# A change to a kernel

A Trainium2 kernel in raw Bass. Each change is traced through the code before it is run; then its result is given, and at the end why.

## The inputs

From the reference program:

~~~python
D_MODEL = 1024
BATCH = 1
SEQ = 512
DEPTH = 1
DEC_BATCH = 8
DEC_SEQ = 1
PAST_LEN = 2048
PAGE_SIZE = 128
N_META = 16
M_HEADS = 4
M_DK = D_MODEL // (2 * M_HEADS)
M_DV = D_MODEL // (2 * M_HEADS)
M_WIDTH = M_HEADS * M_DV
M_CHUNK = 64
A_HD = 64
A_HEADS = D_MODEL // (2 * A_HD)
A_KV_HEADS = 2
A_GROUP = A_HEADS // A_KV_HEADS
A_WIDTH = A_HEADS * A_HD
WINDOW = 128
A_BLOCK = 128
MIX_WIDTH = M_WIDTH + A_WIDTH
REL_BUCKETS = 32
REL_MAX_DIST = 128
N_EXPERTS = 32
TOP_K = 4
D_FF = D_MODEL
SWIGLU_LIMIT = 7.0
SWIGLU_ALPHA = 1.702
MOE_BLOCK = 256
DN_ALPHA = (2.0 * DEPTH) ** 0.25
DN_BETA = (8.0 * DEPTH) ** -0.25
LN_EPS = 1e-5
IN_WIDTHS = (M_HEADS * M_DK, M_HEADS * M_DK, M_WIDTH, M_WIDTH, M_HEADS, M_HEADS,
             A_WIDTH, A_KV_HEADS * A_HD, A_KV_HEADS * A_HD)
N_IN = sum(IN_WIDTHS)
F32 = jnp.float32
kernel_name = 'hymba_mlstm_swa_moe_decode_step'
~~~

The reference program's inputs, by name, type and shape:

~~~text
x_prompt: float32 [1, 512, 1024]
x_sample: float32 [8, 1, 1024]
cache_swa_k: float32 [1, 8, 128, 2, 64]
cache_swa_v: float32 [1, 8, 128, 2, 64]
state_mlstm_C: float32 [1, 8, 4, 128, 128]
state_mlstm_n: float32 [1, 8, 4, 128]
state_mlstm_m: float32 [1, 8, 4]
meta_tokens: float32 [16, 1024]
rel_bias: float32 [32, 8]
w_in: float32 [1, 1024, 2824]
b_igate: float32 [1, 4]
b_fgate: float32 [1, 4]
attn_sinks: float32 [1, 8]
g_mlstm_out: float32 [1, 512]
g_attn_out: float32 [1, 512]
w_out: float32 [1, 1024, 1024]
ln1_g: float32 [1, 1024]
ln1_b: float32 [1, 1024]
w_router: float32 [1, 1024, 32]
b_router: float32 [1, 32]
w_moe1: float32 [1, 32, 1024, 2048]
b_moe1: float32 [1, 32, 2048]
w_moe2: float32 [1, 32, 1024, 1024]
b_moe2: float32 [1, 32, 1024]
ln2_g: float32 [1, 1024]
ln2_b: float32 [1, 1024]
~~~

## The kernel

This version passes the check below. Parts that the changes do not touch are left out, as marked.

~~~python
from contextlib import ExitStack
import numpy as np
import concourse.bass as bass
from concourse import mybir
ALU = mybir.AluOpType
ACT = mybir.ActivationFunctionType
F32 = mybir.dt.float32
I32 = mybir.dt.int32
U32 = mybir.dt.uint32
AX = mybir.AxisListType.X
P = 128
D = 1024
KT = D // P
SEQ, NS, NM = 512, 8, 16
NT = SEQ // P
# ... lines 16 to 21 left out
E, TOPK = 32, 4
GROUPS = (4, 2, 3, 2, 3, 2, 3, 2)
ROUND = len(GROUPS)
# ... lines 25 to 32 left out
AHEAD = E
# ... lines 34 to 44 left out
LISTG = 20
# ... lines 46 to 69 left out
    for tt in range(NT + 1):
# ... lines 71 to 91 left out
UNIT_BANK = [u % BANKS_A if u < EARLY_UNITS else 6 + (u - EARLY_UNITS) % 2 for u in range(len(PLAN))]
# ... lines 93 to 104 left out
        return max(unit_index(kind, c, tt) for tt in range(NT + 1)) + 1
# ... lines 106 to 115 left out
    use = sum(g < len(XBUF[b]) and XBUF[b][g] == XBUF[a % ROUND][g] for b in range(a % ROUND + 1))
    per = XUSE[XBUF[a % ROUND][g]]
    return j * (16 * per) + 16 * (per * (a // ROUND) + use)
PRIME = 2
def scattered_before(j, a, g):
    use = sum(g < GROUPS[i] for i in range(a)) if a >= 0 else -(g < GROUPS[a])
    return j * (16 * YUSE[g]) + 16 * (PRIME + use)
class Chain:
    def __init__(self, eng, sem):
        self.eng, self.sem, self.count, self.base, self.start, self.per_round = eng, sem, {}, {}, {}, {}
    def __call__(self, ins, sem=None, wait=True):
        s = self.sem if sem is None else sem
# ... lines 128 to 143 left out
def decoder_layer(nc, x_prompt, x_sample, cache_k, cache_v, st_C, st_n, st_m, meta, rel_bias, w_in, b_ig, b_fg,
# ... lines 145 to 149 left out
    table = nc.dram_tensor("token_lists", (E, 32, LISTG, 4), F32).ap()
# ... lines 151 to 158 left out
    with ctx:
        def sb(name, n, dt=F32):
            return ctx.enter_context(nc.sbuf_tensor(name, [P, n], dt))
        def sem(name):
            return ctx.enter_context(nc.semaphore(name))
        ring = ctx.enter_context(nc.sbuf_tensor("ring", [P, RING, 2048], F32))
        X = ctx.enter_context(nc.sbuf_tensor("X", [P, NT + 1, D], F32))
# ... lines 166 to 173 left out
        cst = ctx.enter_context(nc.sbuf_tensor("cst", [P, 4, P], F32))
        ident, strict, causal, ones = (cst[:, i, :] for i in range(4))
# ... lines 176 to 238 left out
        keyr, keyg, hot = (vf[0:E, 704 + E * i:704 + E * (i + 1)] for i in range(3))
        keyc0, keyc, rankc = (vf[0:E, 800 + i:801 + i] for i in range(3))
# ... lines 241 to 245 left out
        x1T = vf[:, 1472:2496].rearrange("p (k n) -> p k n", k=KT)
# ... lines 247 to 295 left out
        tokid = sml(5)
        cadd, prime = sml(2), sml(4 * PRIME, 1)
        lists = [sml(2 * n).bitcast(I32).rearrange("p (g c) -> p g c", c=2) for n in GROUPS[0:4]]
        raw = [sml(4 * n).rearrange("p (g w) -> p g w", w=4) for n in GROUPS[0:4]]
        lists, raw = ([v[a % 4][:, 0:GROUPS[a], :] for a in range(ROUND)] for v in (lists, raw))
        cntf = sml(32)
        ovf, cum, key, rank, cap, capq = (sml(32, 1) for _ in range(6))
        tabf = knf[0:1, 1024 + 2 * OVER * E:1024 + 2 * OVER * E + 2 * (AHEAD + OVER)].rearrange("p (c j) -> p c j", c=2)
        tabi = ctx.enter_context(nc.sbuf_tensor("tabi", [1, 2 * (AHEAD + OVER) + 1], I32))
        tab = tabi[:, 0:2 * (AHEAD + OVER)].rearrange("p (c j) -> p c j", c=2)
        n_extra = tabi[0:1, 2 * (AHEAD + OVER):2 * (AHEAD + OVER) + 1]
        PS = ctx.enter_context(nc.psum_tensor("PS", [P, 8, 512], F32))
        def bank(i):
            return PS[:, i, :]
        def heads(b0):
            return PS[:, b0:b0 + 2, :].rearrange("p b (h c) -> p (b h) c", c=256)[:, :, 0:DV + 1]
# ... lines 312 to 315 left out
        unit_mm, unit_act, unit_dve, dve_chain, act_chain = (sem(n) for n in ("unit_mm", "unit_act", "unit_dve", "dve_chain", "act_chain"))
# ... lines 317 to 325 left out
        ln_pow, x1_done, x1_mm, x1_cp = (sem(n) for n in ("ln_pow", "x1_done", "x1_mm", "x1_cp"))
        lg_mm, lg_done, iota_done, top_done = (sem(n) for n in ("lg_mm", "lg_done", "iota_done", "top_done"))
        gexp_done, sel_ready, rank_mm, order_ready, extra_ready = (sem(n) for n in ("gexp_done", "sel_ready", "rank_mm", "order_ready", "extra_ready"))
        place_ready, table_set, table_out, idx_ready = (sem(n) for n in ("place_ready", "table_set", "table_out", "idx_ready"))
        count_mm, order_hot, order_mm = (sem(n) for n in ("count_mm", "order_hot", "order_mm"))
        list_in = [sem("list_in0"), sem("list_in1")]
# ... lines 332 to 338 left out
        s_abc, s_scaled, gt_ready = sem("s_abc"), sem("s_scaled"), sem("gt_ready")
# ... lines 340 to 346 left out
        def landed_w2(j, a, c):
            return j * 8 * ROUND + (BEFORE[W2[a % 2][c]] + 16 * (a // 2 + 1))
        @block.sync
        def _(sp):
            for tt in range(NT):
                sp.dma_start(X[:, tt, :], xp[:, tt, :]).then_inc(x_in[tt], 16)
            sp.wait_ge(zeroed, 1)
            sp.dma_start(X[0:NS, NT, :], x_sample.rearrange("b o d -> (b o) d")).then_inc(x_in[NT], 16)
            sp.dma_start(X[META:SM, NT, :], meta).then_inc(x_in[NT], 16)
            for s, (kind, col) in enumerate(CHUNKS):
# ... lines 357 to 360 left out
                else:
                    first = 2 * (s - 7)
                    for m in range(2):
                        for kv in range(2):
                            a = col + HD * (first + m + G * kv)
# ... lines 366 to 371 left out
            def load_chunk(e, c, s):
                if c < 8:
                    sp.dma_start(slot(s), w1[0, bass.ds(e, 1), P * c:P * c + P, :].rearrange(
                        "e p n -> p (e n)")).then_inc(slot_in[s], 16)
                else:
                    d = c - 8
                    sp.dma_start(rowpair(s), w2[0, bass.ds(e, 1), 2 * P * d:2 * P * d + 2 * P, :].rearrange(
                        "e (p k) n -> p (e k) n", k=2)).then_inc(slot_in[s], 16)
            def load_bias(e):
                sp.dma_start(b1q[0:P:32, :], b1[0, bass.ds(e, 1), :].rearrange("e (t n) -> t (e n)", t=4)).then_inc(b1_in, 16)
# ... lines 382 to 389 left out
            for c in range(6, 12):
                load_chunk(0, c, (W1 + W2[0])[c])
            load_bias(0)
            sp.wait_ge(op_mm, 1 + 2 * NT)
            for c in range(2, 6):
# ... lines 395 to 404 stand in the diff
            load_list(0, 0, 0)
            sp.wait_ge(order_ready, 1)
            load_list(expert_at(1), 1, 1)
            def first_used(j, a, k):
                b = a % ROUND
                if k == 7:
                    sp.wait_ge(l1_mm, first_group(j, a + 1))
                elif k >= EARLY[b]:
                    sp.wait_ge(chunk_used, j * (10 * ROUND) + (10 * a + k + 1))
                else:
                    sp.wait_ge(chunk_used, j * (10 * ROUND) + (10 * a - 2 + k))
                sp.sem_inc(steps, 1)
            def second_used(j, a, c):
                if c == 3:
                    sp.wait_ge(l2_mm, first_group(j, a + 1))
                else:
                    sp.wait_ge(chunk_used, j * (10 * ROUND) + (10 * a + 8 + EARLY[(a + 1) % ROUND] + c))
                sp.sem_inc(steps, 1)
            def expert_loads(j, a):
                n = j * ROUND + a
                left = E - 1 - n if isinstance(n, int) else ROUND
                if left >= 1:
                    e1 = expert_at(n + 1)
                    for k in range(EARLY[a], 8):
                        first_used(j, a, k)
                        load_chunk(e1, k, W1[k])
                        if k == EARLY[a]:
# ... lines 432 to 437 left out
                            if left >= 3:
                                sp.wait_ge(y_done, first_group(j, a) + 2)
                                sp.sem_inc(steps, 1)
                                load_list(expert_at(n + 3), (a + 3) % ROUND, a + 3)
                if left >= 2:
                    e2 = expert_at(n + 2)
                    for k in range(EARLY[(a + 1) % ROUND]):
# ... lines 445 to 458 left out
            for a in range(ROUND):
                expert_loads(0, a)
            with sp.Fori(1, ROUNDS - 1) as j:
                for a in range(ROUND):
                    expert_loads(j, a)
            for a in range(ROUND):
# ... lines 465 to 467 left out
            with sp.Fori(0, OVER) as q:
                with sp.If(q < n_over):
                    sp.wait_ge(y_done, q * 4 + (PER * ROUNDS + 2))
                    sp.sem_inc(steps, 1)
                    sp.wait_ge(idx_ready, q + AHEAD)
                    sp.sem_inc(steps, 1)
                    e = expert_at(q + AHEAD)
                    load_list(e, 0, 0, sp.value_load(tab[0:1, 1, bass.ds(q + AHEAD, 1)], min_val=0, max_val=LISTG - 4))
# ... lines 476 to 482 left out
            for b in range(4):
                sp.wait_ge(y_out[b], n_over * 16 + 16 * (ROUNDS * YUSE[b] + PRIME))
# ... lines 485 to 504 left out
        def _(pool):
# ... lines 506 to 508 left out
            for i in range(4 * PRIME):
                dma(prime[0:1, i:i + 1], consts[0:1, 0:1]).then_inc(y_out[i % 4], 16)
            pool.wait_ge(zeroed, 3)
            dma(table.rearrange("e i g w -> i e (g w)"),
                blank.rearrange("p g w -> p (g w)").unsqueeze(1).to_broadcast([32, E, 4 * LISTG])).then_inc(table_set, 16)
            dma(rel_c, rel_consts).then_inc(rel_in, 16)
            dma(relt, rel_bias).then_inc(rel_in, 16)
            with nc.allow_non_contiguous_dma(reason="a few small columns"):
# ... lines 517 to 521 left out
                dma(sinkb, bass.AP(sinks.tensor, 0, [[0, P], [1, HA]])).then_inc(gb_in, 16)
                for kv in range(2):
                    for b in range(NS):
                        r0 = 32 * kv + G * b
                        dma(sks[r0:r0 + G, 0:1], bass.AP(sinks.tensor, G * kv, [[1, G], [1, 1]])).then_inc(gb_in, 16)
# ... lines 527 to 536 left out
            dma(band_dram, bass.AP(relx.tensor, relx.offset + P - 1, [list(relx.ap[0]), [-1, P], [1, 2 * P]])).then_inc(relw_out, 16)
# ... lines 538 to 556 left out
            for b in range(NS):
                Cb = Cst[:, H * b:H * b + H, :]
                nc.gpsimd.tensor_tensor(Cb, Cb, abc[:, b, :].unsqueeze(2).to_broadcast([P, H, DV]),
# ... lines 560 to 563 left out
            dma(br, bass.AP(b_router.tensor, 0, [[0, P], [1, E]])).then_inc(router_in, 16)
# ... lines 565 to 571 left out
            dma(lng, bass.AP(ln1_g.tensor, 0, [[0, P], [1, D]])).then_inc(ln_in, 16)
            dma(lnb, bass.AP(ln1_b.tensor, 0, [[0, P], [1, D]])).then_inc(ln_in, 16)
            link(nc.gpsimd.memset(powc, -0.5), wait=False)
            nc.gpsimd.iota(iota, [[1, E]], base=0, channel_multiplier=0, allow_small_or_imprecise_dtypes=True)
            nc.gpsimd.iota(tokid, [[P, NT + 1]], base=0, channel_multiplier=1,
# ... lines 577 to 589 left out
            def keep_rows(i):
# ... lines 591 to 593 left out
                dma(x1_dram[P * tt:P * tt + r, :], X[0:r, tt, :]).then_inc(x1_out, 16)
            def list_tokens(i):
                tt = TILES[i]
                r = NS if small(tt) else P
                pool.wait_ge(place_ready, i + 1)
# ... lines 599 to 612 left out
            dma(lng, bass.AP(ln2_g.tensor, 0, [[0, P], [1, D]])).then_inc(ln_in, 16)
            dma(lnb, bass.AP(ln2_b.tensor, 0, [[0, P], [1, D]])).then_inc(ln_in, 16)
# ... lines 615 to 662 left out
        def _(act):
            link = Chain(act, act_chain)
            def empty(kind, a, b):
# ... lines 666 to 670 left out
                src = bank(UNIT_BANK[u])
# ... lines 672 to 792 left out
            def weighted(group, a, g, free):
                act.wait_ge(l2_mm, group + (g + 1))
                act.wait_ge(y_out[g], free)
                nc.scalar.mul(ysb[g], bank(BANK0[a] + g)[:, 0:256], raw[a][:, g, 2:3]).then_inc(y_done, 1)
# ... lines 797 to 810 left out
            for tt in range(NT + 1):
                r = NS if small(tt) else P
                act.wait_ge(y_ready, tt + 1)
                act.dma_start(y_dram[P * tt:P * tt + r, :], X[0:r, tt, :]).then_inc(y_set, 16)
# ... lines 815 to 833 left out
        def _(pe):
            mm, tr = nc.tensor.matmul, nc.tensor.transpose
# ... lines 836 to 839 left out
            def unit(kind, a, b):
# ... lines 841 to 893 left out
                elif kind == "kaT":
                    if a == 0:
                        emptied_unit("kv", 0, NT)
                    for t in range(NT) if a == 0 else [NT]:
                        o = P * t if a == 0 else 0
                        ins = tr(dst[:, o:o + rows_of(t)], kva[0:rows_of(t), t, 0:P], ident[0:rows_of(t), 0:rows_of(t)])
                elif kind == "qs":
                    for h in range(H):
                        ins = tr(dst[0:NS, P * h:P * h + P], qmT[:, h, SEQ:SEQ + NS], ident)
                elif kind == "st":
                    for n in range(NT):
                        ins = mm(dst[:, P * n:P * n + P], kmT[:, a, P * n:P * n + P], qmT[:, a, P * n:P * n + P],
                                 start=True, stop=True)
                elif kind == "am":
                    pe.wait_ge(s_sel, 1)
                    ins = mm(dst[:, 0:NS * H], ones[0:NS, :], Asel.rearrange("p b h -> p (b h)"), start=True, stop=True)
                elif kind == "sk":
# ... lines 911 to 913 left out
                    for b4 in range(4):
                        ins = tr(dst[:, P * b4:P * b4 + P], cK[:, 4 * a + b4, :], ident)
                elif kind == "ss":
# ... lines 917 to 919 left out
                    for b8 in range(NS):
                        ins = mm(dst[:, G * b8:G * b8 + G], KTs[HD * a:HD * a + HD, b8, :],
                                 qaS[HD * a:HD * a + HD, :, b8], start=True, stop=True)
                elif kind == "sc":
                    emptied_unit("ss", 0, 0)
                    emptied_unit("ss", 1, 0)
                    ins = tr(dst[0:64, 0:P], STs, ident)
                elif kind == "sp":
                    pe.wait_ge(s_pn, 1)
                    ins = tr(dst[:, 0:64], SEx, ident[0:64, 0:64])
                elif kind == "so":
                    emptied_unit("sp", 0, 0)
                    pe.wait_ge(cv_in, 16)
                    for kv in range(2):
                        for b8 in range(NS):
                            o = 32 * kv + G * b8
                            ins = mm(dst[0:HD, o:o + G], cV[:, b8, HD * kv:HD * kv + HD], PTs[:, o:o + G], start=True, stop=True)
                elif kind == "nt":
                    pe.wait_ge(s_num, NS)
                    for h in range(H):
                        ins = tr(dst[0:NS, DV * h:DV * h + DV], NUMS[:, :, h], ident)
                elif kind == "sot":
                    emptied_unit("so", 0, 0)
                    for h in range(HA):
                        o = 32 * (h // G) + h % G
                        ins = tr(dst[0:NS, HD * h:HD * h + HD], OTs[:, o:o + 29:G], ident[0:HD, 0:HD])
                ins.then_inc(unit_mm, 1)
            def units_until(first, *key):
                last = unit_index(*key)
                for kind, a, b, who in PLAN[first:last + 1]:
# ... lines 950 to 954 left out
            mm(bank(7)[0:HA, 0:RELW], relt, rel_c[:, 0:RELW], start=True, stop=True).then_inc(rel_mm, 1)
# ... lines 956 to 960 left out
            def new_state(n, k_rows, wv):
                pe.wait_ge(wv_ready, n)
                for h in range(H):
                    ins = mm(heads(4)[:, h, :], k_rows[:, DV * h:DV * h + DV], wv[:, h, :], start=True, stop=True)
                ins.then_inc(state_mm, 1)
            def prompt_chunk(n):
# ... lines 967 to 970 left out
                for h in range(H):
                    mm(heads(0)[:, h, :], qmT[:, h, P * n:P * n + P], CT[:, h, :], start=True, stop=True)
                for h in range(H):
                    ins = mm(heads(2)[:, h, :], Pm[:, h, n, :], vaug[:, n, :].rearrange("p (h c) -> p h c", h=H)[:, h, :],
# ... lines 975 to 977 left out
            def sample_outer(b):
                pe.wait_ge(chunk_read, b // 2 + 1)
                pe.wait_ge(s_vm, b + 1)
                for h in range(H):
                    mm(bank(b % 2)[:, DV * h:DV * h + DV], vms[b % 2][:, DV * h:DV * h + DV], kn[0:NS, NT, DV * h:DV * h + DV],
                       start=True, stop=True)
                mm(bank(2 + b % 2), ident[0:NS, b:b + 1].to_broadcast([NS, P]), qs, start=True, stop=True).then_inc(s_outer, 1)
# ... lines 985 to 1006 left out
            for h in range(H):
                tr(bank(0)[:, DV * h:DV * h + DV], CT[:, h, 0:DV], ident)
            tr(bank(1)[0:H, 0:P], CT[:, :, DV], ident).then_inc(fin_mm, 1)
# ... lines 1010 to 1014 left out
            def scores(i):
# ... lines 1016 to 1018 left out
                for h in range(4 * half, 4 * half + 4):
# ... lines 1020 to 1022 left out
                    if n == 0:
                        mm(dst[:, 0:SM], q, kaT[pr, SEQ:COLS], start=True, stop=True)
                        ins = mm(dst[:, P:2 * P], q, kaT[pr, 0:P], start=True, stop=True)
                    else:
                        ins = mm(dst, q, kaT[pr, P * (n - 1):P * (n + 1)], start=True, stop=True)
                ins.then_inc(at_mm, 1)
            def turn_weights(i):
# ... lines 1030 to 1033 left out
                for h in range(4 * half, 4 * half + 4):
                    for kb in range(2):
                        m = 2 * h + kb
                        w = SM if n == 0 and kb == 0 else P
                        ins = tr(bank(4 + m // 4)[0:w, P * (m % 4):P * (m % 4) + P], Ssb[:, h, P * kb:P * kb + w], ident)
                ins.then_inc(at_tr, 1)
            def weighted_values(i):
# ... lines 1041 to 1043 left out
                for h in range(4 * half, 4 * half + 4):
# ... lines 1045 to 1047 left out
                    mm(dst, PTa[0:k0, 2 * h, :], prev, start=True, stop=False)
                    ins = mm(dst, PTa[:, 2 * h + 1, :], kva[:, n, v], start=False, stop=True)
# ... lines 1050 to 1060 left out
            def turn_rows(i):
# ... lines 1062 to 1068 left out
                for k in range(KT):
                    ins = tr(bank(k // 4)[:, P * (k % 4):P * (k % 4) + r], mix[0:r, tt, P * k:P * k + P], ident[0:r, 0:r])
                ins.then_inc(mt_mm, 1)
            def project(i, half):
# ... lines 1073 to 1077 left out
                if small(TILES[i]):
                    for k in range(KT):
                        if k % 2 == 0:
                            pe.wait_ge(slot_in[(s0 + k // 2) % STREAM], streamed(s0 + k // 2))
                        for t in range(4):
                            ins = mm(bank(2)[32 * t:32 * t + NS, 0:256], mixT[i % 2][:, k, 0:NS],
                                     rowpair((s0 + k // 2) % STREAM)[:, k % 2, 256 * t:256 * t + 256],
                                     start=(k == 0), stop=(k == KT - 1))
                else:
                    for k in range(KT):
                        ins = mm(bank(2 + 2 * (i % 2) + half), mixT[i % 2][:, k, :],
                                 rowpair((s0 + k // 2) % STREAM)[:, k % 2, 512 * half:512 * half + 512],
                                 start=(k == 0), stop=(k == KT - 1))
                ins.then_inc(op_mm, 1)
            def turn_x1(i):
# ... lines 1093 to 1117 stand in the diff
                mm(bank(7)[0:r, 0:E], strict[:, 0:r], SEL[:, i, :], start=(i == 0), stop=True).then_inc(rank_mm, 1)
            turn_rows(0)
            project(0, 0)
# ... lines 1121 to 1132 stand in the diff
            logits(NT)
# ... lines 1134 to 1146 stand in the diff
                r = NS if small(tt) else P
                if tt >= 2:
                    pe.wait_ge(y_ready, tt - 1)
                for half in range(2):
                    ins = mm(bank(4 * (tt % 2) + half)[0:r, :], GTT[:, P * tt:P * tt + r], b2sb[:, 512 * half:512 * half + 512],
                             start=True, stop=True)
                ins.then_inc(b2_mm, 1)
            def turn_tokens(count, a, landed):
                pe.wait_ge(idx_ready, count + 1)
                for g in range(GROUPS[a]):
                    i = XBUF[a][g]
                    pe.wait_ge(xg_in[i], landed[g])
                    for u in range(2):
                        o = 256 * (g % 2) + P * u
                        ins = tr(bank(6 + g // 2)[:, o:o + P], xg[i][:, P * u:P * u + P], ident)
                    if g % 2 == 1 or g == GROUPS[a] - 1:
                        ins.then_inc(xt_mm, 1)
            def first_product(a, k, s, arrived):
                pe.wait_ge(slot_in[s], arrived)
                for g in range(GROUPS[a]):
                    for t in range(4):
                        ins = mm(bank(BANK0[a] + g)[32 * t:32 * t + 32, :],
# ... lines 1169 to 1174 left out
            def turn_activations(group, g):
# ... lines 1176 to 1178 left out
                for u in range(2):
                    ins = tr(bank(6 + g % 2)[:, P * u:P * u + P], lt[g % 2][:, u::2], ident)
                ins.then_inc(turn_mm, 1)
            def second_product(a, group, g, slots, arrived):
                pe.wait_ge(turn_ready, group + (g + 1))
                for f in range(KT):
                    if g == 0 and f % 2 == 0:
                        pe.wait_ge(slot_in[slots[f // 2]], arrived[f // 2])
                    for t in range(4):
                        ins = mm(bank(BANK0[a] + g)[32 * t:32 * t + 32, 0:256],
# ... lines 1189 to 1193 left out
            def expert(j, a):
                n, group, nxt = j * ROUND + a, first_group(j, a), (a + 1) % ROUND
                last = isinstance(n, int) and n == E - 1
                def ahead(k):
# ... lines 1198 to 1206 left out
                ahead(0)
                turn_activations(group, 0)
                ahead(1)
                turn_activations(group, 1)
                for g in range(GROUPS[a]):
                    second_product(a, group, g, W2[a % 2], [landed_w2(j, a, c) for c in range(4)])
                    if g + 2 < GROUPS[a]:
                        ahead(g + 2)
# ... lines 1215 to 1220 left out
            with pe.Fori(0, ROUNDS - 1) as j:
                for a in range(ROUND):
                    expert(j, a)
            for a in range(ROUND):
                expert(ROUNDS - 1, a)
            n_over = pe.value_load(n_extra, min_val=0, max_val=OVER)
            with pe.Fori(0, OVER) as q:
                with pe.If(q < n_over):
                    group = q * 4 + PER * ROUNDS
                    turn_tokens(q + AHEAD, 0, [q * 16 + 16 * (ROUNDS * XUSE[g] + 1) for g in range(4)])
# ... lines 1231 to 1240 left out
            pe.wait_ge(idx_ready, n_over + AHEAD)
# ... lines 1242 to 1244 left out
        def _(dve):
            V = nc.vector
            link = Chain(dve, dve_chain)
            V.memset(X[0:64, NT, :], 0.0).then_inc(zeroed, 1)
# ... lines 1249 to 1258 left out
            def empty(kind, a, b):
                u = unit_index(kind, a, b)
                dve.wait_ge(unit_mm, u + 1)
                src = bank(UNIT_BANK[u])
                if kind == "x":
                    r = rows_of(a)
                    ins = V.tensor_copy(xT[:, 4 * b:4 * b + 4, cols_of(a)],
                                        src.rearrange("p (k n) -> p k n", n=P)[:, :, 0:r])
                elif kind == "kv":
                    ins = V.tensor_copy(kva[0:rows_of(b), b, :], src[0:rows_of(b), 0:CH])
                elif kind == "v":
                    r = rows_of(b)
                    h0 = 2 * (a - 1)
                    ins = V.tensor_copy(vh[0:r, b, h0:h0 + 2, 0:DV], src[0:r, 0:CH].rearrange("p (h c) -> p h c", h=2))
                elif kind == "g":
                    cs = slice(HALF * b, HALF * b + HALF)
                    link(V.tensor_scalar(ra[:, cs], src[0:4, 0:HALF], big_b[0:4, :], None, ALU.add))
                    ins = V.tensor_scalar(rb[:, cs], src[32:36, 0:HALF], bf_b[32:36, :], None, ALU.add)
                elif kind == "k":
                    ins = V.tensor_scalar(kmT[:, a - K0, HALF:COLS], src[:, 0:HALF], float(DV) ** -0.5, None, ALU.mult)
                elif kind == "q":
                    ins = V.tensor_copy(qmT[:, a - Q0, HALF:COLS], src[:, 0:HALF])
                elif kind == "a":
                    link(V.tensor_copy(qaT[:, a - A0, HALF:SEQ], src[:, 0:SEQ - HALF]))
                    ins = V.tensor_copy(qaS[:, a - A0, :], src[:, SEQ - HALF:SEQ - HALF + NS])
                elif kind == "gc":
                    g = src[:, 0:68 * (NT + 1)].rearrange("p (t c) -> p t c", c=68)
                    link(V.tensor_copy(GC[:, 0:NT, :], g[:, 0:NT, :]))
                    ins = V.tensor_copy(GC[0:SM, NT, :], g[0:SM, NT, :])
                elif kind == "ms":
                    ins = V.tensor_copy(Me[:, 0, :], src[:, SM - 1:SM * H:SM])
                elif kind == "mb":
                    link(V.tensor_copy(Me[:, 1:NT + 1, a], src[:, P - 1:SEQ:P]))
                    ins = V.tensor_tensor(Pm[:, a], causal.unsqueeze(1).to_broadcast([P, NT, P]),
                                          src.rearrange("p (n t) -> p n t", n=NT), ALU.subtract)
                elif kind == "kns":
                    dve.wait_ge(relw_out, 16)
                    ins = V.tensor_copy(kn[0:SM, NT, :], src[0:SM, :])
                elif kind == "kaT":
                    ins = V.tensor_copy(kaT[:, SEQ:COLS], src[:, 0:SM])
                elif kind == "qs":
                    ins = V.tensor_copy(qs, src[0:NS, :])
                elif kind == "st":
                    dve.wait_ge(exp_intra, a + 1)
                    ins = V.tensor_tensor(Pm[:, a], Pm[:, a], src.rearrange("p (n t) -> p n t", n=NT), ALU.mult)
                elif kind == "am":
                    ins = V.tensor_copy(abc.rearrange("p b h -> p (b h)"), src[:, 0:NS * H])
                elif kind == "ss":
                    ins = V.tensor_scalar(STs[:, 32 * a:32 * a + 32], src[:, 0:32], HD ** -0.5, None, ALU.mult)
                elif kind == "sc":
                    dve.wait_ge(bs_in, 16 * 2 * NS)
                    ins = V.tensor_tensor(SEx, src[0:64, 0:P], bSs, ALU.add)
                elif kind == "sp":
                    ins = V.tensor_copy(PTs, src[:, 0:64])
                elif kind == "so":
                    ins = V.tensor_copy(OTs, src[0:HD, 0:64])
                elif kind == "nt":
                    ins = V.tensor_tensor(msr, msr, h8(src[0:NS, :]), ALU.mult)
                elif kind == "sot":
                    dve.wait_ge(ns_done, 16)
                    ins = V.tensor_copy(mix[0:NS, NT, 512:1024], src[0:NS, :])
                ins.then_inc(unit_dve, 1)
                dve.wait_ge(unit_dve, emptied(u + 1, "dve"))
            def empty_until(first, *key):
                last = unit_index(*key)
                for kind, a, b, who in PLAN[first:last + 1]:
# ... lines 1325 to 1329 left out
            def cols4(ap, r0=0, r1=P, n=DV + 1):
                return ap.unsqueeze(2).to_broadcast([r1 - r0, H, n])
# ... lines 1332 to 1348 left out
            for dst, data, op in ((rc, rb, ALU.add), (ra, rb, ALU.max)):
                for cs, n, init in ((pmeta, NM, 0.0), (pprompt, SEQ, dst[:, COLS - 1:COLS])):
                    link(V.tensor_tensor_scan(dst[:, cs], one.to_broadcast([4, n]), data[:, cs], init, ALU.mult, op))
                if dst is rc:
                    for cs in (pmeta, pprompt):
                        link(V.tensor_tensor(rb[:, cs], ra[:, cs], rc[:, cs], ALU.subtract))
            for cs in (pmeta, pprompt):
# ... lines 1356 to 1358 left out
                link(ins) if cs is pmeta else link(ins, gate_rows)
# ... lines 1360 to 1373 left out
            link(V.tensor_tensor(Asel, ident[0:NS, 0:NS].unsqueeze(2).to_broadcast([NS, NS, H]),
                                 sa.unsqueeze(1).to_broadcast([NS, NS, H]), ALU.mult), s_sel)
# ... lines 1376 to 1388 left out
            def own_value(b):
                link(V.tensor_scalar(h8(vms[b % 2]), vh[0:NS, NT, :, 0:DV], ident[0:NS, b:b + 1], None, ALU.mult), s_vm)
# ... lines 1391 to 1455 left out
            S4 = PS[:, 0:4, :].rearrange("p b (h k) -> p (b h) k", h=2)
# ... lines 1457 to 1480 left out
            def attended(i):
                n, half = i // 2, i % 2
                dve.wait_ge(at_pv, i + 1)
                link(V.tensor_tensor(mix[:, n, 512 + 256 * half:768 + 256 * half].rearrange("p (h c) -> p h c", h=4),
                                     bank(4 + 2 * half)[:, 0:256].rearrange("p (h c) -> p h c", h=4),
                                     den4[:, 4 * half:4 * half + 4].unsqueeze(2).to_broadcast([P, 4, HD]), ALU.mult), at_out)
# ... lines 1487 to 1493 left out
            def turned_rows(i):
                r = NS if small(TILES[i]) else P
                dve.wait_ge(mt_mm, i + 1)
                link(V.tensor_tensor(mixT[i % 2][:, :, 0:r], PS[:, 0:2, :].rearrange("p b (k n) -> p (b k) n", n=P)[:, :, 0:r],
                                     gcol.unsqueeze(2).to_broadcast([P, KT, r]), ALU.mult), mt_cp)
# ... lines 1499 to 1501 left out
            link(V.tensor_scalar(vals[:, :, :, 0], tokid.unsqueeze(2).to_broadcast([P, NT + 1, TOPK]), 4.0, None, ALU.mult))
# ... lines 1503 to 1505 left out
            link(V.tensor_scalar(keyc0, tokid[0:E, 0:1], -1.0, None, ALU.mult))
            link(V.tensor_scalar(keyc0[0:1], keyc0[0:1], 1e5, None, ALU.add))
            def residual_half(i, half):
                tt = TILES[i]
                z = X[:, tt, 512 * half:512 * half + 512]
# ... lines 1511 to 1513 left out
            def residual_small():
                z = X[0:NS, NT, :]
# ... lines 1516 to 1522 left out
            def normalise(i):
                tt = TILES[i]
                r = NS if small(tt) else P
                z = X[0:r, tt, :]
                if i == 0:
                    dve.wait_ge(ln_in, 32)
                link(V.tensor_scalar(nbias[0:r], bag[0:r, 0:1], -1.0, None, ALU.mult))
                link(V.scalar_tensor_tensor(z, z, nbias[0:r], lng[0:r, :], ALU.add, ALU.mult))
                dve.wait_ge(ln_pow, i + 1)
# ... lines 1532 to 1539 stand in the diff
                if i == 0:
                    dve.wait_ge(router_in, 32)
                dve.wait_ge(lg_mm, i + 1)
                link(V.tensor_tensor(LG[0:r, tt, :], bank(6)[0:r, 0:E], br[0:r, :], ALU.add), lg_done)
                link(V.max(top8[0:r, tt, :], LG[0:r, tt, :]))
# ... lines 1545 to 1547 left out
                link(V.tensor_tensor(OH[i % 2][0:r], iota[0:r, :].unsqueeze(1).to_broadcast([r, TOPK, E]),
                                     idxf[0:r, tt, :].unsqueeze(2).to_broadcast([r, TOPK, E]), ALU.is_equal))
# ... lines 1550 to 1554 left out
            def give_places(i):
                tt = TILES[i]
                r = NS if small(tt) else P
                dve.wait_ge(gexp_done, i + 1)
                link(V.reciprocal(gsum[0:r, tt:tt + 1], gsum[0:r, tt:tt + 1]))
                link(V.tensor_tensor(vals[0:r, tt, :, 2], gat[0:r, tt, :], gsum[0:r, tt:tt + 1].to_broadcast([r, TOPK]), ALU.mult))
                dve.wait_ge(rank_mm, i + 1)
                link(V.tensor_tensor(OR[0:r], OH[i % 2][0:r], bank(7)[0:r, 0:E].unsqueeze(1).to_broadcast([r, TOPK, E]), ALU.mult))
                link(V.tensor_reduce(r4[0:r], OR[0:r], AX, ALU.add))
                link(V.tensor_scalar(g4[0:r], r4[0:r], -15.5, 1.0 / 32, ALU.add, ALU.mult))
                link(V.tensor_scalar(g4[0:r], g4[0:r], MAGIC, None, ALU.add))
                link(V.tensor_scalar(g4[0:r], g4[0:r], -MAGIC, 1.0 - 32.0 * LISTG, ALU.add, ALU.mult))
                link(V.scalar_tensor_tensor(r4[0:r], r4[0:r], float(LISTG), g4[0:r], ALU.mult, ALU.add))
                link(V.scalar_tensor_tensor(place[0:r, tt, :], idxf[0:r, tt, :], 32.0 * LISTG, r4[0:r], ALU.mult, ALU.add), place_ready)
            def gates_by_expert(i, done=None):
                tt = TILES[i]
                r = NS if small(tt) else P
                link(V.tensor_tensor(OG[0:r], OH[i % 2][0:r], vals[0:r, tt, :, 2].unsqueeze(2).to_broadcast([r, TOPK, E]), ALU.mult))
                link(V.tensor_reduce(GT_[0:r, tt, :], OG[0:r].rearrange("p k e -> p e k"), AX, ALU.add), done)
            turned_rows(0)
            turned_rows(1)
            residual_small()
            centre(0)
# ... lines 1578 to 1591 stand in the diff
            give_places(NT - 1)
# ... lines 1593 to 1598 stand in the diff
            link(V.tensor_scalar(keyg, keyr, keyc, None, ALU.is_gt))
            link(V.tensor_reduce(rankc, keyg, AX, ALU.add))
            link(V.tensor_scalar(hot, iota[0:E, :], rankc, None, ALU.is_equal), order_hot)
            cnt = cntf[0:1, :]
            link(V.tensor_copy(cnt, bank(2)[0:1, 0:E]))
            link(V.memset(tab, 0))
            ids = iota[0:1, 0:E]
            order = tab[:, 0, 0:E].rearrange("p (i h o) -> p i h o", h=4, o=2)
            dve.wait_ge(order_mm, 2)
# ... lines 1608 to 1614 stand in the diff
            def read_list(a, m, landed, placed):
                dve.wait_ge(list_in[m % 2], landed)
                for g in range(GROUPS[a]):
                    dve.wait_ge(y_out[g], placed[g])
# ... lines 1619 to 1632 stand in the diff
            link(V.scalar_tensor_tensor(cap, cap, 64.0, capq, ALU.add, ALU.add))
            link(V.tensor_tensor(cum, cnt, cap, ALU.subtract))
            c4 = cmpo[:, 0:4, :].rearrange("p q e -> p (q e)").rearrange("p (e b) -> p e b", b=4)
            link(V.tensor_tensor(c4, cum.unsqueeze(2).to_broadcast([1, E, 4]),
                                 times128.unsqueeze(1).to_broadcast([1, E, 4]), ALU.is_gt))
            link(V.tensor_reduce(ovf, c4, AX, ALU.add))
            link(V.tensor_tensor_scan(cum, ones[0:1, 0:1].to_broadcast([1, E]), ovf, 0.0, ALU.mult, ALU.add))
            link(V.tensor_tensor(cmpq, cum.unsqueeze(1).to_broadcast([1, OVER, E]),
                                 iota[0:1, 0:OVER].unsqueeze(2).to_broadcast([1, OVER, E]), ALU.is_le))
            link(V.tensor_tensor(cmpo, cmpq, ovf.unsqueeze(1).to_broadcast([1, OVER, E]), ALU.mult))
            to, tb = tabf[:, 0, AHEAD:AHEAD + OVER], tabf[:, 1, AHEAD:AHEAD + OVER]
# ... lines 1644 to 1647 left out
            link(V.tensor_tensor(cmpq, to.unsqueeze(2).to_broadcast([1, OVER, E]), ids.unsqueeze(1).to_broadcast([1, OVER, E]),
                                 ALU.is_equal))
            link(V.tensor_tensor(cmpq, cmpq, cap.unsqueeze(1).to_broadcast([1, OVER, E]), ALU.mult))
# ... lines 1651 to 1655 left out
            link(V.tensor_copy(tab[:, :, AHEAD:AHEAD + OVER], tabf[:, :, AHEAD:AHEAD + OVER]))
# ... lines 1657 to 1666 left out
                    dve.wait_ge(turn_mm, group + (g - 1))
                link(V.tensor_scalar(lt[g % 2], ht[:, 1::2], LIMIT, -LIMIT, ALU.min, ALU.max))
                link(V.scalar_tensor_tensor(lt[g % 2], lt[g % 2], 1.0, gt, ALU.add, ALU.mult))
                dve.wait_ge(sig_ready, group + (g + 1))
                link(V.tensor_tensor(lt[g % 2], lt[g % 2], sg, ALU.mult), a_ready)
# ... lines 1672 to 1678 stand in the diff
                    activations(group, a, g)
            link.loop([(dve_chain, 3 * PER), (idx_ready, ROUND), (b1_shuf, ROUND), (g_ready, PER), (a_ready, PER)])
            with dve.Fori(0, ROUNDS - 1) as j:
                link.start_round(j)
                for a in range(ROUND):
# ... lines 1684 to 1686 left out
            link.end_loop(ROUNDS - 1)
            for a in range(ROUND):
                expert(ROUNDS - 1, a)
            link.loop([(dve_chain, 12), (idx_ready, 1), (b1_shuf, 1), (g_ready, 4), (a_ready, 4)])
            n_over = dve.value_load(n_extra, min_val=0, max_val=OVER)
# ... lines 1692 to 1698 stand in the diff
                        activations(q * 4 + PER * ROUNDS, 0, g)
                    link.end_round()
                    dve.sem_inc(steps, 1)
            link = Chain(dve, f_chain)
# ... lines 1703 to 1758 left out
~~~

## The check

Each version is built for the chip and then run in the instruction-level simulator with its race detector on. The run must end, and the outputs must be finite and agree with the reference within bounds. A version can fail by a data race, a semaphore race, a deadlock, NaN or inf, wrong values, a read of memory that it has not written, or a refusal by the build. The simulator fills memory that was never written with NaN and refuses most reads of bytes that still belong to an earlier tile. The race detector takes semaphore waits and drains, with what follows from them, as order. Queue order serves between TensorE's matmuls and transposes, except in the row-tile case below; on another engine it does not order a compute instruction's write after an earlier compute instruction's read, whatever the distance. It also counts as data races, when nothing orders them, two engines on one PSUM bank and 32-partition quadrant, reads included; two matmuls from different row tiles of one tiling mode into one bank and quadrant; and two Pool instructions in which different Q7 cores both read or both write the same 16 partitions, the cores being counted from each operand's start partition. A wait on an engine's compute instruction covers its earlier compute instructions. Most reads of SBUF or PSUM bytes last written under another tensor's name are refused, padding included.

## Change 1, to the kernel above

~~~diff
--- before.py
+++ after.py
@@ -395,10 +395,9 @@
                 load_chunk(0, c, W1[c])
             def load_list(e, a, m, first=None):
                 n = GROUPS[a]
-                for c in range(4):
-                    src = table[bass.ds(e, 1), :, 0:n, :] if first is None else table[bass.ds(e, 1), :, bass.ds(first, n), :]
-                    sp.dma_start(raw[a][32 * c:32 * c + 32].rearrange("p g w -> p (g w)"),
-                                 src.rearrange("e i g w -> (e i) (g w)")).then_inc(list_in[m % 2], 16)
+                src = table[bass.ds(e, 1), :, 0:n, :] if first is None else table[bass.ds(e, 1), :, bass.ds(first, n), :]
+                sp.dma_start(raw[a].rearrange("p g w -> p (g w)"),
+                             src.rearrange("e i g w -> e i (g w)").to_broadcast([4, 32, 4 * n])).then_inc(list_in[m % 2], 16)
             def expert_at(count):
                 return sp.value_load(tab[0:1, 0, bass.ds(count, 1)], min_val=0, max_val=E - 1)
             sp.wait_ge(table_out, 16 * TOPK * (NT + 1))
@@ -1093,25 +1092,27 @@
                 tt = TILES[i]
                 r = NS if small(tt) else P
                 pe.wait_ge(x1_done, i + 1)
-                if i:
+                if 0 < i < NT:
                     pe.wait_ge(lg_done, i)
-                if i >= 2:
-                    pe.wait_ge(place_ready, i - 1)
+                    if i > 1:
+                        pe.wait_ge(place_ready, i)
                 for k in range(KT):
-                    ins = tr(bank(6 + k // 4)[:, P * (k % 4):P * (k % 4) + r], X[0:r, tt, P * k:P * k + P], ident[0:r, 0:r])
+                    ins = tr(bank((6 if i < NT else 0) + k // 4)[:, P * (k % 4):P * (k % 4) + r], X[0:r, tt, P * k:P * k + P], ident[0:r, 0:r])
                 ins.then_inc(x1_mm, 1)
             def logits(i):
                 r = NS if small(TILES[i]) else P
                 pe.wait_ge(x1_cp, i + 1)
                 if i == 0:
                     pe.wait_ge(router_in, 32)
+                if i == NT:
+                    pe.wait_ge(lg_done, NT)
                 for k in range(KT):
                     ins = mm(bank(6)[0:r, 0:E], x1T[:, k, 0:r], wr[:, k, :], start=(k == 0), stop=(k == KT - 1))
                 ins.then_inc(lg_mm, 1)
             def rank_tokens(i):
                 r = NS if small(TILES[i]) else P
                 pe.wait_ge(sel_ready, i + 1)
-                pe.wait_ge(x1_cp, min(i + 2, NT + 1))
+                pe.wait_ge(x1_cp, i + 1)
                 if i:
                     pe.wait_ge(place_ready, i)
                     mm(bank(7)[0:r, 0:E], ones[:, 0:r], SUM[:, i - 1, :], start=True, stop=False)
@@ -1121,12 +1122,12 @@
             turn_rows(1)
             for i in range(1, NT + 1):
                 project(i, 0)
+                if i >= 2:
+                    rank_tokens(i - 2)
                 project(i, 1)
                 if i < NT:
                     turn_rows(i + 1)
                 turn_x1(i - 1)
-                if i >= 2:
-                    rank_tokens(i - 2)
                 logits(i - 1)
             turn_x1(NT)
             rank_tokens(NT - 1)
@@ -1134,13 +1135,13 @@
             rank_tokens(NT)
             mm(bank(2)[0:E, 0:E], ones[:, 0:E], SUM[:, NT, :], start=True, stop=True)
             mm(bank(2)[0:E, E:E + 1], SUM[:, NT, :], ones[:, 0:1], start=True, stop=True).then_inc(count_mm, 1)
-            pe.wait_ge(order_hot, 1)
-            mm(bank(3)[0:1, 0:E], tokid[0:E, 0:1], hot, start=True, stop=True).then_inc(order_mm, 1)
-            mm(bank(3)[0:1, E:2 * E], rankc, ident[0:E, 0:E], start=True, stop=True).then_inc(order_mm, 1)
             pe.wait_ge(gt_ready, 1)
             for tt in range(NT + 1):
                 ins = tr(bank(4 + tt // 4)[0:E, P * (tt % 4):P * (tt % 4) + P], GT_[:, tt, :], ident)
             ins.then_inc(gt_mm, 1)
+            pe.wait_ge(order_hot, 1)
+            mm(bank(3)[0:1, 0:E], tokid[0:E, 0:1], hot, start=True, stop=True).then_inc(order_mm, 1)
+            mm(bank(3)[0:1, E:2 * E], rankc, ident[0:E, 0:E], start=True, stop=True).then_inc(order_mm, 1)
             pe.wait_ge(gt_cp, 1)
             pe.wait_ge(b2_in, 16)
             for tt in range(NT + 1):
@@ -1532,8 +1533,9 @@
                 link(V.scalar_tensor_tensor(z, z, rstd[0:r], lnb[0:r, :], ALU.mult, ALU.add), x1_done)
             def turned_x1(i):
                 r = NS if small(TILES[i]) else P
+                b0 = 6 if i < NT else 0
                 dve.wait_ge(x1_mm, i + 1)
-                link(V.tensor_copy(x1T[:, :, 0:r], PS[:, 6:8, :].rearrange("p b (k n) -> p (b k) n", n=P)[:, :, 0:r]), x1_cp)
+                link(V.tensor_copy(x1T[:, :, 0:r], PS[:, b0:b0 + 2, :].rearrange("p b (k n) -> p (b k) n", n=P)[:, :, 0:r]), x1_cp)
             def choose(i):
                 tt = TILES[i]
                 r = NS if small(tt) else P
@@ -1578,14 +1580,14 @@
             normalise(0)
             for i in range(1, NT + 1):
                 residual_half(i, 0)
+                if i >= 2:
+                    give_places(i - 2)
+                    gates_by_expert(i - 2)
                 residual_half(i, 1)
                 centre(i)
                 if i < NT:
                     turned_rows(i + 1)
                 turned_x1(i - 1)
-                if i >= 2:
-                    give_places(i - 2)
-                    gates_by_expert(i - 2)
                 normalise(i)
                 choose(i - 1)
             turned_x1(NT)
@@ -1593,6 +1595,7 @@
             choose(NT)
             gates_by_expert(NT - 1)
             give_places(NT)
+            gates_by_expert(NT, gt_ready)
             dve.wait_ge(count_mm, 1)
             link(V.scalar_tensor_tensor(keyr, bank(2)[0:E, 0:E], float(E), keyr0, ALU.mult, ALU.add))
             link(V.scalar_tensor_tensor(keyc, bank(2)[0:E, E:E + 1], float(E), keyc0, ALU.mult, ALU.add))
@@ -1608,7 +1611,6 @@
             link(V.tensor_copy(order[:, :, :, 0], bank(3)[0:1, 0:16].rearrange("p (h i) -> p i h", h=4)))
             link(V.tensor_copy(order[:, :, :, 1], bank(3)[0:1, 16:32].rearrange("p (i h) -> p i h", h=4)), order_ready)
             link(V.tensor_copy(rank, bank(3)[0:1, E:2 * E]))
-            gates_by_expert(NT, gt_ready)
             dve.wait_ge(gt_mm, 1)
             link(V.tensor_copy(GTT[:, 0:SEQ], bank(4)[0:E, :]))
             link(V.tensor_copy(GTT[:, SEQ:NTOK], bank(5)[0:E, 0:NS]), gt_cp)
@@ -1619,14 +1621,15 @@
                 dve.sem_inc(steps, 1)
                 link(V.tensor_tensor(lists[a], raw[a][:, :, 0:2], cadd.unsqueeze(1).to_broadcast([P, GROUPS[a], 2]), ALU.add),
                      idx_ready)
-            read_list(0, 0, 64, [16 * PRIME] * 4)
             dve.wait_ge(x1_out, 16 * (NT + 1))
             for tt in range(NT + 1):
+                if tt == 2:
+                    read_list(0, 0, 16, [16 * PRIME] * 4)
                 r, b0 = NS if small(tt) else P, 4 * (tt % 2)
                 dve.wait_ge(b2_mm, tt + 1)
                 link(V.scalar_tensor_tensor(X[0:r, tt, :], X[0:r, tt, :], ALPHA, PS[0:r, b0:b0 + 2, :].rearrange("p b n -> p (b n)"),
                                             ALU.mult, ALU.add), y_ready)
-            read_list(1, 1, 64, [16 * PRIME] * 4)
+            read_list(1, 1, 16, [16 * PRIME] * 4)
             link(V.tensor_scalar(times128, iota[0:1, 0:4], float(P), None, ALU.mult))
             link(V.tensor_scalar(cap, rank, 16.0, 32.0, ALU.is_lt, ALU.mult))
             link(V.tensor_scalar(capq, rank, 4.0, 32.0, ALU.is_lt, ALU.mult))
@@ -1672,7 +1675,7 @@
             def expert(j, a):
                 n, group, ahead = j * ROUND + a, first_group(j, a), (a + 2) % ROUND
                 if not (isinstance(n, int) and n + 2 >= E):
-                    read_list(ahead, a, j * 32 * ROUND + 64 * (1 + (a + 2) // 2),
+                    read_list(ahead, a, j * 8 * ROUND + 16 * (1 + (a + 2) // 2),
                               [scattered_before(j, a - 1, g) for g in range(GROUPS[ahead])])
                 spread_bias(n)
                 for g in range(GROUPS[a]):
@@ -1692,7 +1695,7 @@
             with dve.Fori(0, OVER) as q:
                 with dve.If(q < n_over):
                     link.start_round(q)
-                    read_list(0, 0, q * 64 + 64 * (AHEAD // 2 + 1),
+                    read_list(0, 0, q * 16 + 16 * (AHEAD // 2 + 1),
                               [q * 16 + 16 * (ROUNDS * YUSE[g] + PRIME) for g in range(4)])
                     spread_bias(q + E)
                     for g in range(4):
~~~

### Trace

1. The diff, in order.
- `load_list`: four DMAs into 32-partition strips of `raw[a]` become one DMA with a `[4, 32, 4n]` broadcast source; `list_in[m % 2]` gains 16 per list instead of 64.
- `turn_x1`: guards on `lg_done` and `place_ready` change; i = NT goes to banks 0 and 1 instead of 6 and 7.
- `logits`: i = NT waits `lg_done` NT. `rank_tokens`: the `x1_cp` wait becomes i + 1.
- PE loop: `rank_tokens(i - 2)` moves between the two `project` calls.
- PE tail: the `GT_` transposes (banks 4, 5) go before the order products (bank 3).
- `turned_x1`: reads banks 0:2 for i = NT.
- DVE loop: `give_places(i - 2)` and `gates_by_expert(i - 2)` move between the residual halves.
- DVE tail: `gates_by_expert(NT, gt_ready)` moves before `count_mm`.
- `read_list(0, ...)` moves into the `tt` loop; the `landed` constants fall from 64 to 16 units.

2. List DMA. Per partition the destination is 4n floats over 128 partitions. The source is `table[e, :, 0:n, :]`, whose (g w) run is contiguous with 4n elements, repeated 4 times over 32 rows. Both sides hold 512n elements, and partition 32c + i receives row i, as in the strips. The printed ranks differ (`[128, 4n]` against `[4, 32, 4n]`). Whether the builder demands equal ranks is not shown by any printed line, so this stays a small open risk. The destination steps partitions through dim 0 only, which is legal. With a leading source dim of 4, the DMA uses at most 4 engines. The Trainium skill's DMA page says that on HWDGE the sequencer adds the remaining 16 − k, so the total is still 16.

3. List counts. Lists 0 and 1 land at 16 on each semaphore. With j = 0, a = 0, list 2 waits 16 * (1 + 1) = 32, the second load on `list_in[0]`. With a = 1, list 3 waits 32 on `list_in[1]`. With a = 7, list 9 waits 16 * (1 + 4) = 80, the fifth load on its parity. A round adds 4 loads of 16 = 64 = 8 * ROUND per parity, matching `j * 8 * ROUND`. Overflow: AHEAD = 32, so 16 loads came earlier on parity 0, and q = 0 waits 16 * 17. The counts close.

4. `read_list(0)` at tt == 2. Does PE need it in order to finish the b2 loop? PE at tt = 2, 3, 4 waits `y_ready` 1, 2, 3. `y_ready` 1 and 2 come before the list read, and 3 comes after it. The list read needs `table_out`, fed by places already given, and the primed `y_out`. PE asks for `idx_ready` only in `turn_tokens`, after the loop. No cycle appears.

5. PE order around the moved rank. `residual_small()` and `project(0, 0)` make TILES[0] the small tile. The run is:
- i = 1: project(1,0), project(1,1), turn_rows(2), turn_x1(0), logits(0).
- i = 2: project(2,0), rank_tokens(0), project(2,1), turn_rows(3), turn_x1(1), logits(1).
- i = 3: project(3,0), rank_tokens(1), project(3,1), turn_rows(4), turn_x1(2), logits(2).
- i = 4: project(4,0), rank_tokens(2), project(4,1), turn_x1(3), logits(3).
- Tail: turn_x1(4), rank_tokens(3), logits(4), rank_tokens(4).
So `turn_x1(i)` now follows `rank_tokens(i - 1)`, where it used to follow `rank_tokens(i - 2)`.

6. Rank against the x1 copy. `rank_tokens(0)` writes bank 7 after `x1_cp` 1, so `turned_x1(0)` has finished reading banks 6 and 7. The next transposes into bank 7 now come later on PE, so i + 1 is enough. For rank 3, `turn_x1(4)` is in banks 0 and 1, so `x1_cp` 4 is enough. This closes.

7. Is bank 7 free when `turn_x1` writes it? Its reader is `give_places`: `OH[i % 2][0:r], bank(7)[0:r, 0:E]...`, which signals `place_ready`. For i = 3 the code waits `place_ready` 3, which covers rank 2. For i = 2 it waits 2, covering rank 1. For i = 1 it needs `place_ready` 1 for rank 0, but the wait sits under `if i > 1:`. Only `x1_done` 2 and `lg_done` 1 are waited.

8. Do those two waits cover the read? DVE order:
- i = 1: residual halves, centre(1), turned_rows(2), turned_x1(0), normalise(1) giving `x1_done` 2, choose(0) giving `lg_done` 1.
- i = 2: residual_half(2,0), give_places(0), gates, residual_half(2,1), centre(2), turned_rows(3), turned_x1(1).
Both signals are raised before `give_places(0)` starts. That read also waits for `gexp_done` 1 and `rank_mm` 1.

9. Could an intermediate PE instruction carry the wait? project(2,1) writes bank 3; its wait lines are left out. It needs mixT[0], filled by turned_rows(2) in DVE iteration 1. turn_rows(3) writes banks 0 and 1, and their last reader is also turned_rows(2), with `mt_cp` 3. `turned_rows(3)` comes after give_places(0), but it consumes turn_rows(3), so it cannot be its precondition. The purpose of those steps calls for nothing from iteration 2 of DVE. After rank_tokens(0), PE can therefore reach turn_x1(1) while DVE reads bank 7. `X[0:r, tt, 512:1024]` goes to bank 7 on rows 0 to 127, the same quadrant as the 8 small-tile rows. The Trainium skill's PSUM page says TensorE write against VectorE read on one bank and quadrant collides unless ordered. This is an unordered pair, both as an overwrite of columns 0:32 and as a bank conflict.

10. Remaining PSUM places. turn_x1(4) in banks 0 and 1 waits `x1_done` 5, behind turned_rows(4) on DVE. logits(4) in bank 6 waits `lg_done` 4, after choose(3). `rank_tokens(i)` waits `place_ready` i, so the previous rank result has been read.

11. gates_by_expert(0) precedes choose(1), and choose(2), which reuses OH[0], comes later. `gt_ready` is raised before DVE waits `count_mm`. PE raises `count_mm`, transposes into banks 4 and 5, then waits `order_hot`. DVE reaches `order_hot` without `gt_mm`, so no cycle forms. Bank 4's earlier residual reads precede `gt_ready`.

12. Weighing. The list arithmetic, the tail reorder and the move to banks 0 and 1 hold. The broadcast DMA's rank difference is a minor doubt at build. The missing `place_ready` 1 before turn_x1(1) leaves bank 7 written by TensorE while VectorE may be reading rank 0's result, and nothing printed orders them. The forecast is a data race on bank 7, possibly with corrupted places behind it.

Verdict before the run: it fails with a data race (chance of passing: 9 in 100).

### Result

The version failed with a data race.

~~~text
PsumBankConflict: PSUM bank conflict (core 0): PE WRITE(PS) and the earlier DVE READ(PS) both use PSUM bank 7, partitions 0-31, and nothing orders them: the earlier instruction is DVE instruction #302 and engine PE is only synchronized with DVE instructions through #297.
Prior Instruction I-11035 : DVE TensorTensor wait:S[rank_mm]>=1 out=[dt.float32@vaug_set+1088:[[2580, 8], [1, 128]]] in=[dt.float32@vaug_set+832:[[2580, 8], [1, 128]], dt.float32@PS_set+3584:[[4096, 8], [0, 4], [1, 32]]] op=AluOpType.mult  update:S[dve_chain]++1
Current Instruction I-6337 :  PE Matmult out=[dt.float32@PS_set+3584:[[4096, 128], [1, 128]]] in=[dt.float32@cst_set:[[512, 128], [1, 128]], dt.float32@X_set+512:[[5120, 128], [1, 128]]] start_tensor_calc=True stop_tensor_calc=True is_transpose=True tile_size=(128, 128) tile_position=(0, 0) 
~~~

## Trying a fix

Steps 7 to 9 found it: I-6337 is the bank 7 transpose of `turn_x1(1)`, I-11035 (DVE #302) the read in `give_places(0)`, beyond the #297 that PE has waited for. `place_ready` 1, kept from i = 1 by `if i > 1:`, must be waited there.

~~~diff
--- before.py
+++ after.py
@@ -1095,6 +1095,5 @@
                 if 0 < i < NT:
                     pe.wait_ge(lg_done, i)
-                    if i > 1:
-                        pe.wait_ge(place_ready, i)
+                    pe.wait_ge(place_ready, i)
                 for k in range(KT):
                     ins = tr(bank((6 if i < NT else 0) + k // 4)[:, P * (k % 4):P * (k % 4) + r], X[0:r, tt, P * k:P * k + P], ident[0:r, 0:r])
~~~

`place_ready` 1 comes from the end of `give_places(0)`, after its bank 7 read, so the transpose follows it. A deadlock is the new risk: `give_places(0)` needs `rank_mm` 1, which PE issues before `project(2, 1)` and `turn_x1(1)`, and it precedes `residual_half(2, 1)` on DVE, so no cycle shows. Calls 2 and 3 keep their waits, and i = NT avoids bank 7. A fault hidden later in the list loads or the tail remains possible. Chance of passing: 90 in 100.

The patched version passed the check.

The run confirms that the wait for `place_ready` 1 orders the bank 7 pair and that no deadlock follows; the patched version was not run on a chip. The patch cures the fault. It gives up overlap between `turn_x1(1)` and `give_places(0)`, including the transposes for k below 4, which go to bank 6. The wait could instead stand before k = 4; that form was not run. The try's argument against a deadlock names only `rank_mm` 1. `give_places(0)` also waits for `gexp_done` 1, whose increment is in lines left out, so that part rests on the pass.

## Why change 1 failed

The deciding rule is on the Trainium skill's PSUM page: two engines on one bank and quadrant need an order. That page says an overlapping write and read raise `PSUM_COLLISION` and can return wrong data. Columns 0 to 31 are also overwritten, so results on a chip can be wrong when the timing meets; the version was not run there.

Before the change, `turn_x1(1)` ran ahead of every rank product, and `rank_tokens(0)` waited for `x1_cp` 2.

The trace in hindsight. The forecast was right. Steps 7 and 8 decided it.

Step 5 is false in part: "`turn_x1(i)` now follows `rank_tokens(i - 1)`" holds for i = 1, 2 and 3. `turn_x1(4)` follows `rank_tokens(2)`, as the step's own listing shows.

Step 4 is false in one detail: PE asks for `idx_ready` outside `turn_tokens` too, in the printed `pe.wait_ge(idx_ready, n_over + AHEAD)`. That wait also comes after the b2 loop, so the step's conclusion stands.

Step 9 rested on left-out waits in `project` and `turn_rows`; the message confirms that none of them covered the read. The first run already settled the open doubt of step 2 about a refusal by the build, since the simulator was reached. The pass of the patched version agrees with the list counts and the tail order of steps 3, 4 and 11.

To carry over. When a product into a shared PSUM bank is moved ahead of another writer of that bank, check for each index, the first above all, that the next writer in the same quadrant is ordered after the product's reader, by its own wait, an earlier wait on its engine or a chain of waits. Signals raised before that read on the reader's engine do not give this order.
